# A change to a kernel

A Trainium2 kernel in raw Bass. Each change is traced through the code before it is run; then its result is given, and at the end why.

## The inputs

From the reference program:

~~~python
D_MODEL = 1024
BATCH = 1
SEQ = 256
DEPTH = 2
NORM_EPS = 1e-6
D_FF = 256 * ((8 * D_MODEL // 3 + 255) // 256)
CHUNK = 64
MIX_W = D_MODEL
M_DH = 64
M_W = MIX_W // 4
M_HEADS = M_W // M_DH
R_DH = 64
R_W = MIX_W // 4
R_HEADS = R_W // R_DH
ROPE_BASE = 10000.0
G_DH = 128
G_W = MIX_W - M_W - R_W
G_HEADS = G_W // G_DH
CONV_K = 4
IN_SIZES = (M_W, M_W, M_W, M_W, M_HEADS, M_HEADS,
            R_W, R_W, R_W, R_W,
            G_W, G_W, G_W, G_W, G_HEADS, G_HEADS)
IN_W = sum(IN_SIZES)
D_MIX = D_MODEL
GLA_HEADS = 4
GLA_WIDTH = D_MIX // 2
GLA_DV = GLA_WIDTH // GLA_HEADS
GLA_DK = GLA_DV // 2
GLA_GATE_RANK = 16
GLA_GATE_NORMALIZER = 16.0
SGU_WIDTH = D_MIX - GLA_WIDTH
SGU_GROUPS = 4
SGU_GROUP_DIM = SGU_WIDTH // SGU_GROUPS
SGU_WINDOW = 128
COL_Q = GLA_HEADS * GLA_DK
COL_K = GLA_HEADS * GLA_DK
COL_V = GLA_WIDTH
COL_R = GLA_WIDTH
COL_A = GLA_GATE_RANK
COL_SU = SGU_WIDTH
COL_SV = SGU_WIDTH
PEER_HEADS = 8
PEER_NKEYS = 128
PEER_TOPK = 16
PEER_DQ = 256
def setup_inputs(seed=0):
    out = dict(first_inputs(seed))
    for name, value in second_inputs(seed + 1).items():
        if name != "x":
            out[name + "_2"] = value
    return out
def setup_inputs(seed=0):
    import zlib
    import numpy as np
    out = dict(_drawn_inputs(seed))
    spreads = {}
    factors = {'m_i_bias': 64.0,
     'm_out_norm': 4.452,
     'r_out_norm': 4.469,
     'g_out_norm': 3.413,
     'ffn2_norm': 3.595,
     'b_gate_2': 4.482,
     'gla_norm_g_2': 7.229,
     'sgu_ln_g_2': 7.656,
     'sgu_ln_b_2': 18.335,
     'sgu_b_2': 17.37}
    for name, (base, spread) in spreads.items():
        noise = np.random.default_rng([zlib.crc32(name.encode()), seed]).standard_normal(out[name].shape)
        drawn = base * np.exp(spread * noise) if base else spread * noise
        out[name] = __import__('jax').numpy.asarray(drawn.astype(out[name].dtype))
    for name, factor in factors.items():
        out[name] = (out[name] * factor).astype(out[name].dtype)
    return out
~~~

## The kernel

This version passes the check below. Parts that the changes do not touch are left out, as marked.

~~~python
from contextlib import ExitStack
import numpy as np
import concourse.bass as bass
from concourse import mybir
F32 = mybir.dt.float32
U32 = mybir.dt.uint32
F32R = mybir.dt.float32r
F16 = mybir.dt.float16
ALU = mybir.AluOpType
ACT = mybir.ActivationFunctionType
AX_X = mybir.AxisListType.X
P = 128
D = 1024
T = 256
NB = T // P
DC = D // P
DEPTH = 2
D_FF = 2816
FT = D_FF // P
SBUF_BASE = 16512
RING = 3
SPLIT = 3
NKEYS = 128
TOPK = 16
PH = 8
HK = PH * TOPK
# ... lines 27 to 31 left out
UNITS_BODY = 12
U_FIRST = 92
POOL_LOWS = 18
EXP_AT = (19, 39, 76)
ZEROED = 16
# ... lines 37 to 43 stand in the diff
C_RET, C_COS, C_SIN, C_N1 = 0, 1024, 1088, 1152
P_FFN1, P_MIX, P_FFN2, P_Y, P_CONV = 0, 8, 16, 24, 32
# ... lines 46 to 50 left out
Q_TOK = Q_K1 + 256
Q_N = Q_TOK + 1
# ... lines 53 to 78 left out
    for part, stages in parts:
# ... lines 80 to 86 left out
def build_program(nc, x, stream, consts, consts1, levels, p1, p2, swt, wa, wgu, rows1, rows2, rows3, out):
    ctx = ExitStack()
    with ctx:
        def sem(name):
            return ctx.enter_context(nc.semaphore(name))
# ... lines 92 to 100 stand in the diff
        wsp = at("wsp", place, [P, SPLIT, 2, 1024], F32R)
        place += 4 * SPLIT * 2048
# ... lines 103 to 121 stand in the diff
        topi = at("topi", place + 1024, [P, 2 * PH, TOPK], U32)
        posi = at("posi", place + 3072, [P, PH, TOPK], U32)
# ... lines 124 to 127 left out
        pr2 = at("pr2", place, [P, DEPTH, Q_N])
        place += -(-4 * DEPTH * Q_N // 32) * 32
        st = at("st", place, [P, 32])
        moments = st[:, 24:28].rearrange("p (b s) -> p b s", b=NB)
        gmx = at("gmx", place + 128, [P, PH])
# ... lines 133 to 136 left out
        back = (back0, back1, back23[:, 0, :], back23[:, 1, :])
        assert SBUF_BASE + place + 1248 + 1024 <= nc.sbuf_usable_end and SBUF_BASE >= nc.sbuf_base
        W = [ctx.enter_context(nc.psum_tensor(f"work{i}", [P, 512], F32)) for i in range(4)]
        ACC = [ctx.enter_context(nc.psum_tensor(f"acc{i}", [P, 512], F32)) for i in range(4)]
        ident = cst[:, C_ID:C_ID + 128]
# ... lines 142 to 144 left out
        used = [0]
# ... lines 146 to 232 left out
        used[0] = mark
# ... lines 234 to 249 left out
        sq2 = area(512)
# ... lines 251 to 258 stand in the diff
        slot_loaded = [sem(f"slot_loaded{i}") for i in range(RING)]
        unit_done = sem("unit_done")
# ... lines 261 to 274 left out
        h_back = sem("h_back")
# ... lines 276 to 281 stand in the diff
        zeroed = sem("zeroed")
        scattered = sem("scattered")
        oh_equal = sem("oh_equal")
# ... lines 285 to 291 stand in the diff
        high_done = sem("high_done")
# ... lines 293 to 296 left out
        act_low = sem("act_low")
# ... lines 298 to 301 left out
        def ev(name):
            if name not in named:
                named[name] = sem(name)
            return named[name]
# ... lines 306 to 309 left out
        class Group:
            def __init__(self, part, name):
                self.k, self.j, self.u = BASE[part, name]
            def bank(self, q):
                return W[(self.k + q) % 4]
            def claim(self, pe, q, it=0):
                n = (self.k + q) // 4
                if n > 0:
                    pe.wait_ge(bank_free[(self.k + q) % 4], n + it)
            def ready(self, eng, q):
                eng.wait_ge(job_done, self.j + q + 1)
            def ready_unit(self, eng, i, it=0):
                eng.wait_ge(unit_done, self.u + i + 1 + it)
            def free(self, ins, q):
                ins.then_inc(bank_free[(self.k + q) % 4], 1)
            def freed(self, eng, q, it=0):
                eng.wait_ge(bank_free[(self.k + q) % 4], (self.k + q) // 4 + 1 + it)
            def unit(self, pe, i, it=0):
                n = self.u + i
                pe.wait_ge(low_done, n + 1 + it)
                return wsp[:, n % SPLIT, :, :]
        class Pairs(Group):
            def bank(self, c):
                return W[(self.k + c // 2) % 4][:, T * (c % 2):T * (c % 2) + T]
            def both(self, c):
                return W[(self.k + c // 2) % 4][:, :]
            def free(self, ins, c, n=1):
# ... lines 337 to 344 stand in the diff
            def __call__(self, ins):
# ... lines 346 to 348 left out
        class Splitter:
            def __init__(self, eng, high):
                self.eng, self.high, self.next = eng, high, 0
            def one(self, n, it=0, body=6):
                src, dst = ring[:, n % RING, :], wsp[:, n % SPLIT, :, :]
                if self.high:
                    self.eng.wait_ge(slot_loaded[n % RING], 16 * (n // RING + 1) + (16 * body // RING) * it)
                    if n >= SPLIT:
                        self.eng.wait_ge(unit_done, n - SPLIT + 1 + body * it)
                    self.eng.activation(dst[:, 0, :], src, ACT.Copy).then_inc(high_done, 1)
                else:
                    self.eng.wait_ge(high_done, n + 1 + body * it)
                    self.eng.tensor_tensor(dst[:, 1, :], src, dst[:, 0, :].bitcast(F32), ALU.subtract)\
                        .then_inc(low_done, 1)
            def upto(self, n):
                while self.next <= min(n, UNITS - 1):
                    self.one(self.next)
                    self.next += 1
# ... lines 367 to 381 left out
        def _(sp):
            sp.dma_start(h[:, 0, :], x[0:P, :]).then_inc(x_in[0], 16)
            sp.dma_start(h[:, 1, :], x[P:T, :]).then_inc(x_in[1], 16)
            sp.dma_start(cst[:, :], consts).then_inc(first_in, 16)
            sp.dma_start(pr1[:, :, :], p1.rearrange("l p n -> p l n")).then_inc(first_in, 16)
            for n in range(RING):
                sp.dma_start(ring[:, n, :], stream[n]).then_inc(slot_loaded[n], 16)
            def load(n, it=0, body=0):
                sp.wait_ge(low_done, n - RING + 1 + body * it)
                sp.dma_start(ring[:, n % RING, :], stream[bass.ds(it * body + n, 1)].rearrange("a p n -> p (a n)"))\
                  .then_inc(slot_loaded[n % RING], 16)
            def loads(a, b):
                rounds = (b - a) // RING
                if rounds > 1:
# ... lines 396 to 398 left out
                    a += RING * rounds
                for n in range(a, min(b, UNITS)):
# ... lines 401 to 415 stand in the diff
                U, U2, V = (Group(f"peer{l}", name) for name in ("U", "U2", "V"))
# ... lines 417 to 423 left out
                for q in range(full * UNITS_BODY, NKEYS - 2):
                    load(U.u + ahead + q)
                    if q < U_FIRST:
                        act_out(U, l, q, q)
# ... lines 428 to 434 stand in the diff
                for q in range(NKEYS - 2, NKEYS):
                    act_out(U2, l, q, q - U_FIRST)
                sp.wait_ge(unit_done, V.u)
                second_back(l, 2)
                second_back(l, 3)
# ... lines 440 to 446 stand in the diff
                with sp.Fori(0, full) as it:
                    for q in range(UNITS_BODY):
# ... lines 449 to 455 left out
            for b in range(NB):
                sp.wait_ge(ev("out_ready"), b + 1)
                sp.dma_start(out[P * b:P * b + P, :], h[:, b, :]).then_inc(stored, 16)
            sp.wait_ge(stored, 16 * NB)
        served = [0]
        def serve(pool, a, times=1):
            for _ in range(times):
                served[0] += 1
                pool.wait_ge(ev("square_ready"), served[0])
                pool.tensor_tensor(a, a, mhalf.broadcast_to(a.shape), ALU.pow).then_inc(ev("rsqrt_ready"), 1)
# ... lines 466 to 486 left out
        def _(pool):
            def load_rows(a, b):
                pool.dma_start(rows[:, 0:a.shape[0]], a.partition_broadcast(P)).then_inc(rows_in, 16)
                pool.dma_start(rows[:, 1024:1024 + b.shape[0]], b.partition_broadcast(P)).then_inc(rows_in, 16)
# ... lines 491 to 512 left out
            for l in range(DEPTH):
# ... lines 514 to 538 left out
                pool.dma_start(saved, h).then_inc(h_saved, 16)
                pool.wait_ge(h_saved, 16 * (l + 1))
                U = Group(f"peer{l}", "U")
                first = U.u + 3
                pool.wait_ge(low_done, first)
                with pool.Fori(0, POOL_LOWS // RING) as it:
                    for n in range(first, first + RING):
                        pool.wait_ge(high_done, n + 1 + RING * it)
# ... lines 547 to 553 stand in the diff
                        pool.wait_ge(scattered, ROUND * (PH * l + i))
                    for n in range(TOPK * i, TOPK * i + TOPK):
# ... lines 556 to 568 stand in the diff
        def _(pe):
            PARTS = ((0, 0), (0, 1), (1, 0))
            def busy_bank(G, q, n):
                G.claim(pe, q)
                for _ in range(n):
                    pe.matmul(G.bank(q)[:, :], lhsT=xsp[:, 0, 6, 0:128],
                              rhs=xcs[:, 4, :, :].rearrange("p s t -> p (s t)"), start=True, stop=True)
            def product_unit(G, i, out_, it=0, x=None):
                w = G.unit(pe, i, it)
                for c in range(DC):
                    if x is not None:
# ... lines 580 to 583 left out
                mm.then_inc(unit_done, 1)
            def wide_unit(G, i, out_, it=0, x=None):
# ... lines 586 to 593 left out
                mm.then_inc(unit_done, 1)
            def norm_xT(part, src, first, second, busy, between=None):
                G = Pairs(part, "xT")
                for q in range(4):
                    G.claim(pe, q)
                for _ in range(busy):
                    pe.matmul(G.both(6), lhsT=xsp[:, 0, 6, 0:128], rhs=xcs[:, 4, :, :].rearrange("p s t -> p (s t)"),
                              start=True, stop=True)
                for c in range(DC):
                    if c == 0:
                        pe.wait_ge(ev(first[0]), first[1])
                    elif c == DC // 2 and first[0] == "xs_ready":
                        pe.wait_ge(ev(first[0]), first[1] + 1)
                    pe.transpose(G.bank(c)[:, 0:128], src[:, 0, 128 * c:128 * c + 128], ident)
                if between is not None:
                    acc_claim(pe, between)
                    for _ in range(6):
                        pe.matmul(ACC[0][:, :], lhsT=xsp[:, 0, 6, 0:128],
                                  rhs=xcs[:, 4, :, :].rearrange("p s t -> p (s t)"), start=True, stop=True)
                for c in range(DC):
                    if c == 0:
                        pe.wait_ge(ev(second[0]), second[1])
                    elif c == DC // 2 and second[0] == "xs_ready":
# ... lines 617 to 632 left out
            def down_unit(G, i, act, first, last, it=0):
                w = G.unit(pe, i, it)
                for b in range(NB):
                    order = [(m, n) for n in range(2) for m in range(3)] if last else [(m, n) for m in range(3) for n in range(2)]
                    for m, n in order:
                        pa, pw = PARTS[m]
                        mm = pe.matmul(ACC[2 * b + n][:, :], lhsT=act[:, pa, 128 * b:128 * b + 128],
                                       rhs=w[:, pw, 512 * n:512 * n + 512],
                                       start=(first and m == 0), stop=(last and m == 2))
                        if last and m == 2 and n == 0:
                            mm.then_inc(ev("half_block"), 1)
                    if last and b == 0:
                        mm.then_inc(ev("first_block"), 1)
                mm.then_inc(unit_done, 1)
# ... lines 647 to 1087 left out
            def peer(part, l):
# ... lines 1089 to 1119 left out
                pe.wait_ge(ev("sel_ready"), 3 * (l + 1))
# ... lines 1121 to 1124 left out
                U2 = Group(part, "U2")
                for q in range(U_FIRST, NKEYS):
                    U2.claim(pe, q - U_FIRST)
                    product_unit(U2, q - U_FIRST, U2.bank(q - U_FIRST)[:, 0:T])
                    for g in range(groups_behind(q - 1), groups_behind(q)):
# ... lines 1130 to 1133 left out
                        slot = oh[:, g % OH_SLOTS]
# ... lines 1135 to 1138 left out
                        mm.then_inc(g_done, 1)
                G = Group(part, "V")
                pe.wait_ge(g_moved, GROUPS * (l + 1))
# ... lines 1142 to 1148 stand in the diff
                    for q in range(6):
# ... lines 1150 to 1155 stand in the diff
                mix1(f"mix1{l}", l)
                ffn(f"ffn2{l}", 3 * l + 3, (2 * l + 1) * FT)
# ... lines 1158 to 1161 left out
        def _(act):
            step = Chain(act, act_step)
            split = Splitter(act, True)
            def xsp_highs(part, name, gain, first=0, n=DC, dst=xsp):
                G = Group(part, name)
                for q in range(n):
                    c = first + q
                    G.ready(act, q)
                    act.activation(dst[:, 0, c, :], G.bank(q)[:, 0:T], ACT.Copy,
                                   scale=1.0 if gain is None else gain[:, c:c + 1]).then_inc(xsp_high, 1)
# ... lines 1172 to 1218 left out
                def gate(t, it=0):
                    G.freed(act, 2 * t, it)
                    if tiles + t >= 2:
                        act.wait_ge(prod_done, tiles + t - 1 + 2 * it)
                    act.activation(sil[:, t % 2, :], gsum[:, t % 2, :], ACT.Silu).then_inc(silu_done, 1)
# ... lines 1224 to 1481 left out
            def peer(part, l):
# ... lines 1483 to 1491 left out
                for q in range(4):
                    G.ready(act, q)
                    G.free(act.activation(sc1[:, 512 * q:512 * q + 512], G.bank(q)[:, :], ACT.Copy), q)
                G, U2 = Group(part, "U"), Group(part, "U2")
# ... lines 1496 to 1510 stand in the diff
                exponentials(0, selv[:, 0, 2, 0:HK // 2])
# ... lines 1512 to 1514 left out
                exponentials(2, selv[:, 1, 2, :])
                activate_all(EXP_AT[2], U_FIRST)
# ... lines 1517 to 1554 stand in the diff
            for l in range(DEPTH):
                ffn(f"ffn1{l}", l, P_FFN1, f"ffn2{l - 1}" if l else None, 2 * l * FT)
# ... lines 1557 to 1564 left out
        def _(dve):
            step = Chain(dve, dve_step)
            ts, tt, stt = dve.tensor_scalar, dve.tensor_tensor, dve.scalar_tensor_tensor
# ... lines 1568 to 1605 left out
            def rms(part, gain):
                rms_scale()
                for b in range(NB):
                    scaled()
                    for n in range(2):
                        s = slice(512 * n, 512 * n + 512)
                        ts(xs[:, b, s], h[:, b, s], st[:, 2 + b:3 + b], None, ALU.mult).then_inc(ev("xs_ready"), 1)
# ... lines 1613 to 1620 left out
                    dve.wait_ge(first_in, 32)
# ... lines 1622 to 1634 stand in the diff
                    hs = h[:, b, 512 * n:512 * n + 512]
# ... lines 1636 to 1643 left out
            def add_to_h(part, last, scale_acc, scale_h):
                add_block(0, last, scale_acc, scale_h)
                add_block(1, last, scale_acc, scale_h)
                h_added(dve, part)
            def ffn(part, l, gain, tiles):
# ... lines 1649 to 1665 left out
                def low(t, it=0):
                    dve.wait_ge(prod_done, tiles + t + 1 + 2 * it)
                    dve.wait_ge(act_high, tiles + t + 1 + 2 * it)
                    tt(hsp[:, t % 2, 1, :], prod[:, t % 2, :], hsp[:, t % 2, 0, :].bitcast(F32), ALU.subtract)\
                        .then_inc(act_low, 1)
# ... lines 1671 to 1686 left out
                gate_sum(FT - 1)
                split.upto(G.u + 3 * FT - 1)
# ... lines 1689 to 1695 stand in the diff
                    summed[0] += 1
                    dve.wait_ge(ev("head_sums"), summed[0])
                    ts(ss[:, b, :], ss[:, b, :], 1.0 / d, eps, ALU.mult, ALU.add).then_inc(ev("square_ready"), 1)
# ... lines 1699 to 1707 left out
            def mix1(part, l):
# ... lines 1709 to 1953 left out
                for b in range(NB):
                    summed[0] += 1
                    dve.wait_ge(ev("head_sums"), summed[0])
                    ts(ssq[:, b, :], ssq[:, b, :], 1.0 / 128, EPS1, ALU.mult, ALU.add).then_inc(ev("square_ready"), 1)
# ... lines 1958 to 1967 left out
                ins.then_inc(ev("y_ready"), 1)
# ... lines 1969 to 1975 stand in the diff
                for b in range(NB):
# ... lines 1977 to 1991 left out
                if part is None:
                    dve.memset(st[:, 31:32], 0.0).then_inc(side_free, 1)
# ... lines 1994 to 2018 left out
            def mix2(part, l):
# ... lines 2020 to 2108 left out
                dve.memset(st[:, 31:32], 0.0).then_inc(rows_free, 1)
# ... lines 2110 to 2125 left out
                dve.memset(st[:, 30:31], 0.0).then_inc(ev("y_ready"), 1)
# ... lines 2127 to 2133 stand in the diff
                step(dve.match_replace(tmp, vals[:, 0:8], src, LOWEST))
# ... lines 2135 to 2138 left out
            def peer(part, l):
                split.upto(Group(part, "tt").u + 1)
                x_lows(part, None)
                U = Group(part, "U")
# ... lines 2143 to 2183 left out
                def less_the_first(b, first, n):
                    g3 = by_head(b, first, n)
# ... lines 2186 to 2188 left out
                def gates_of(b, first, n):
                    exps[0] += 1
                    g3 = by_head(b, first, n)
# ... lines 2192 to 2199 stand in the diff
                    step(ts(spots[:, k], selv[:, 0, 0, k], 256.0, pr2[:, l, Q_TOK:Q_TOK + 1], ALU.mult, ALU.add))
# ... lines 2201 to 2212 left out
                dve.wait_ge(low_done, split.next)
# ... lines 2214 to 2219 left out
                dve.memset(st[:, 31:32], 0.0).then_inc(acc_free, 1)
# ... lines 2221 to 2251 left out
                for m in range(2):
# ... lines 2253 to 2258 stand in the diff
                S = Group(part, "selT")
# ... lines 2260 to 2267 left out
                def one_hot(g):
                    n = GROUPS * l + g
                    if g >= OH_SLOTS:
                        dve.wait_ge(g_done, n - OH_SLOTS + 1)
                    slot = oh[:, g % OH_SLOTS]
# ... lines 2273 to 2275 left out
                def gate_parts(g):
                    n = GROUPS * l + g
                    dve.wait_ge(oh_equal, n + 1)
                    slot = oh[:, g % OH_SLOTS]
# ... lines 2280 to 2289 left out
                U2 = Group(part, "U2")
# ... lines 2291 to 2302 stand in the diff
                gate(1)
# ... lines 2304 to 2307 left out
                for q in range(NKEYS - 4, NKEYS):
# ... lines 2309 to 2320 stand in the diff
                    low(j)
# ... lines 2322 to 2328 stand in the diff
            for l in range(DEPTH):
# ... lines 2330 to 2376 left out
    first = {n: u for n, (_, _, u) in BASE.items()}
    def put(part, name, a, i=0, step=1):
# ... lines 2379 to 2399 left out
        for name, at, n in (("ttk", 0, 4), ("ttv", 4, 4), ("ttq0", 8, 2), ("ttq1", 10, 2), ("ttm0", 12, 2), ("ttm1", 14, 2)):
# ... lines 2401 to 2404 left out
        for at, name in ((P_FFN1, "ffn1_norm"), (P_MIX, "mix_norm"), (P_FFN2, "ffn2_norm")):
# ... lines 2406 to 2411 left out
        gates = np.concatenate([s[4], s[5], s[14], s[15]], 1)
# ... lines 2413 to 2433 left out
    rows2 = np.stack([np.stack([v["ln_in_g_2"], v["ln_in_b_2"]])] +
                     [np.stack([v[f"ln{n}_g_2"][l], v[f"ln{n}_b_2"][l]]) for l in range(DEPTH) for n in (1, 2)])
# ... lines 2436 to 2452 left out
~~~

## The check

Each version is built for the chip and then run in the instruction-level simulator with its race detector on. The run must end, and the outputs must be finite and agree with the reference within bounds. A version can fail by a data race, a semaphore race, a deadlock, NaN or inf, wrong values, a read of memory that it has not written, or a refusal by the build. The simulator fills memory that was never written with NaN and refuses most reads of bytes that still belong to an earlier tile. The race detector takes semaphore waits and drains, with what follows from them, as order. Queue order serves between TensorE's matmuls and transposes, except in the row-tile case below; on another engine it does not order a compute instruction's write after an earlier compute instruction's read, whatever the distance. It also counts as data races, when nothing orders them, two engines on one PSUM bank and 32-partition quadrant, reads included; two matmuls from different row tiles of one tiling mode into one bank and quadrant; and two Pool instructions in which different Q7 cores both read or both write the same 16 partitions, the cores being counted from each operand's start partition. A wait on an engine's compute instruction covers its earlier compute instructions. Most reads of SBUF or PSUM bytes last written under another tensor's name are refused, padding included.

## Change 1, to the kernel above

~~~diff
--- before.py
+++ after.py
@@ -37,7 +37,20 @@
 RESTORE_AT = 40
 OH_SLOTS = 3
 GATE_SCALE = 2.0 ** 15
-GROUPS = P // 4
+FETCHED = 64
+TD = T - FETCHED
+KEPT = TD - P
+GROUPS = KEPT // 4
+HALF_K = TOPK // 2
+ROWS = PH * HALF_K
+SLOTS = 7
+ROUNDS = ROWS // SLOTS
+BY_POOL = (1, 3, 5)
+BATCH = 16
+BATCHES = ROWS // BATCH
+SEGMENTS = ((0, 2, 1), (2, 4, 2), (4, 6, 3), (6, 9, 4))
+ROW_AT = (1, 2, 4, 6, 7, 9, 11)
+USES = [len(range(s, ROWS, SLOTS)) for s in range(SLOTS)]
 ROUND = 16 * TOPK
 C_ID, C_TRI, C_ONE, C_IOTA = 0, 128, 256, 384
 C_N = C_IOTA + 128
@@ -92,9 +105,22 @@
         def at(name, place, shape, dt=F32):
             t = nc.alloc_sbuf_tensor_at(name, shape, dt, offset=SBUF_BASE + place)
             return t[tuple(slice(0, n) for n in shape)]
-        arena = at("arena", 0, [P, NKEYS * T])
+        arena = at("arena", 0, [P, NKEYS * TD])
         ysp = at("ysp", 0, [P, 2, 4, T], F32R)
         scratch = at("scratch", 0, [P, NKEYS * T])
+        place = 4 * NKEYS * TD
+        fetched = at("fetched", place, [P, SLOTS, D])
+        place += 4 * SLOTS * D
+        acts = at("acts", place, [P, 4, P])
+        place += 16 * P
+        gidx = at("gidx", place, [P, 2, HK], U32)
+        place += 8 * HK
+        fgate = at("fgate", place, [P, HK])
+        place += 4 * HK
+        coef = at("coef", place, [P, ROWS])
+        place += 4 * ROWS
+        assert place <= 4 * NKEYS * T
+        packed = fetched[:, 0, :]
         place = 4 * NKEYS * T
         ring = at("ring", place, [P, RING, 1024])
         place += 4 * RING * 1024
@@ -103,19 +129,22 @@
         xcs = at("xsp", place, [P, DC, 2, T], F32R)
         xsp = xcs.rearrange("p c s t -> p s c t")
         back23 = at("back23", place, [P, 2, T])
+        row_total = at("row_total", place + 2048, [P, D])
+        row_total2 = at("row_total2", place + 2048 + 4 * D, [P, D])
+        fold = at("fold", place + 2048 + 8 * D, [P, 192])
         place += 16384
         h = at("h", place, [P, NB, D])
         sc1 = at("scores", place, [P, 2048])
         rows = at("rows_sb", place + 8192, [P, 2048])
         oh = at("one_hots", place, [P, OH_SLOTS, 3, 2, NKEYS, 2], F16)
         selT = at("selT", place + 8192 + 4 * 1280, [P, 4, P], F16)
-        acts = at("acts", place + 8192 + 4 * 1536, [P, 4, P])
         hits = at("hits", place + 8192 + 4 * 768, [P, 2048], F16)
         topf2 = at("topf2", place + 8192 + 4 * 1792, [P, 2 * PH, TOPK, 2], F16)
         cst = at("cst", place + 16384, [P, C_N])
         iota2 = at("iota2", place + 16384 + 4 * C_TRI, [P, NKEYS, 2], F16)
         place += 16384 + 4 * C_N
         hsp = at("hsp", place, [P, 2, 2, T], F32R)
+        gsp = at("gsp", place, [P, 2, TD, 2], F32R)
         spots = at("spots", place + 2048, [P, HK], U32)
         back1 = at("back1", place + 4096, [P, T])
         topv = at("topv", place, [P, 2 * PH, TOPK])
@@ -251,8 +280,9 @@
         ssq2 = area(NB, 4)
         bst = area(NB, 6)
         bag = area(NB, 2)
+        assert used[0] <= NKEYS * TD
         qT = arena[:, 0:16 * T].rearrange("p (a t) -> p a t", a=16)
-        gates = arena[:, :].rearrange("p (j t) -> p j t", j=NKEYS)[:, :, P:T]
+        gates = arena[:, :].rearrange("p (j t) -> p j t", j=NKEYS)[:, :, P:TD]
         selv = rows[:, 0:3 * 2 * HK].rearrange("p (b s k) -> p b s k", b=NB, s=3)
         cand = rows[:, 768:1792].rearrange("p (h n) -> p h n", h=PH // 2)
         cand2 = rows[:, 1792:2048]
@@ -276,6 +306,7 @@
         saved = nc.dram_tensor("h_saved_dram", (P, NB, D), F32, kind="Internal").ap()
         second_dram = [nc.dram_tensor(f"second_dram{l}", (NKEYS * P * T, 1), F32, kind="Internal").ap() for l in range(DEPTH)]
         second_rows = [d.rearrange("(j p t) o -> j p (t o)", j=NKEYS, p=P) for d in second_dram]
+        value_rows = stream.rearrange("n p d -> (n p) d")
         row_dram = [nc.dram_tensor(f"row_dram{l}", (4, T), F32, kind="Internal").ap() for l in range(DEPTH)]
         rows_out = sem("rows_out")
         bm_in = sem("bm_in")
@@ -285,7 +316,15 @@
         oh_ready = sem("oh_ready")
         g_done = sem("g_done")
         g_moved = sem("g_moved")
-        acts_out = sem("acts_out")
+        rows_moved = sem("rows_moved")
+        gates_moved = sem("gates_moved")
+        row_in = [sem(f"row_in{i}") for i in range(SLOTS)]
+        elem_in = sem("elem_in")
+        totals_clear = sem("totals_clear")
+        row_scaled = sem("row_scaled")
+        used_dve = sem("used_dve")
+        used_pool = sem("used_pool")
+        packed_out = sem("packed_out")
         acts_slot = [sem(f"acts_slot{i}") for i in range(4)]
         back_in = [sem(f"back_in{i}") for i in range(4)]
         gated = sem("gated")
@@ -337,8 +376,11 @@
                 ins.then_inc(bank_free[(self.k + c // 2) % 4], n)
             def freed(self, eng, c):
                 eng.wait_ge(bank_free[(self.k + c // 2) % 4], (self.k + c // 2) // 4 + 1 + c % 2)
-        def spills(slot):
-            return len([j for j in range(U_FIRST, NKEYS) if j % 4 == slot])
+        SPILLS = NKEYS // 4
+        def by_dve(m):
+            return len([n for n in range(m) if n % SLOTS not in BY_POOL])
+        def by_pool(m):
+            return len([n for n in range(m) if n % SLOTS in BY_POOL])
         class Chain:
             def __init__(self, eng, semaphore):
                 self.eng, self.sem, self.n = eng, semaphore, 0
@@ -401,15 +443,12 @@
                     load(n)
             def act_out(U, l, j, q, it=0):
                 U.freed(sp, q, (UNITS_BODY // 4) * it)
-                if j < U_FIRST:
-                    sp.dma_start(second_rows[l][bass.ds(it * UNITS_BODY + j, 1)][:, :, P:T].rearrange("a p t -> p (a t)"),
-                                 arena[:, bass.ds(it * (UNITS_BODY * T) + j * T + P, P)]).then_inc(acts_out, 16)
-                else:
-                    sp.dma_start(second_rows[l][j][:, P:T], acts[:, j % 4, :]).then_inc(acts_slot[j % 4], 16)
+                sp.dma_start(second_rows[l][bass.ds(it * UNITS_BODY + j, 1)][:, :, P:T].rearrange("a p t -> p (a t)"),
+                             acts[:, j % 4, :]).then_inc(acts_slot[j % 4], 16)
             def second_back(l, j, it=0):
                 if j >= 4:
                     sp.wait_ge(gated, NKEYS * l + j - 3 + it * UNITS_BODY)
-                sp.dma_start(back[j % 4], second_rows[l][bass.ds(it * UNITS_BODY + j, 1)].rearrange("a p t -> p (a t)"))\
+                sp.dma_start(back[j % 4][:, 0:TD], second_rows[l][bass.ds(it * UNITS_BODY + j, 1)][:, :, 0:TD].rearrange("a p t -> p (a t)"))\
                   .then_inc(back_in[j % 4], 16)
             at_unit = RING
             for l in range(DEPTH):
@@ -428,7 +467,8 @@
                     else:
                         act_out(U2, l, q, q - U_FIRST)
                     if q == NKEYS - 6:
-                        sp.wait_ge(acts_out, 16 * U_FIRST * (l + 1))
+                        for s in range(4):
+                            sp.wait_ge(acts_slot[s], 16 * (SPILLS * l + 1))
                         sp.wait_ge(scattered, ROUND * PH * (l + 1))
                         second_back(l, 0)
                         second_back(l, 1)
@@ -440,7 +480,7 @@
                 load(U.u + ahead + NKEYS - 2)
                 load(U.u + ahead + NKEYS - 1)
                 for s in range(4):
-                    sp.wait_ge(acts_slot[s], 16 * (l + 1) * spills(s))
+                    sp.wait_ge(acts_slot[s], 16 * SPILLS * (l + 1))
                 for j in range(4, 7):
                     second_back(l, j)
                 full = (NKEYS - 7) // UNITS_BODY
@@ -547,7 +587,33 @@
                         dst = wsp[:, n % SPLIT, :, :]
                         pool.tensor_tensor(dst[:, 1, :], ring[:, n % RING, :], dst[:, 0, :].bitcast(F32), ALU.subtract)                            .then_inc(low_done, 1)
                 pool.wait_ge(zeroed, 16 * ZEROED * (l + 1))
+                def low_halves(a):
+                    return a.rearrange("p (h k) -> p h k", h=PH)[:, :, 0:HALF_K]
+                def high_halves(a):
+                    return a.rearrange("p (h k) -> p h k", h=PH)[:, :, HALF_K:TOPK]
+                def place_of(m):
+                    return TOPK * (m // HALF_K) + m % HALF_K
+                def fetch(m):
+                    r, k = m % SLOTS, place_of(m)
+                    if m >= SLOTS:
+                        if r in BY_POOL:
+                            pool.wait_ge(used_pool, by_pool(ROWS) * l + by_pool(m - SLOTS + 1))
+                        else:
+                            pool.wait_ge(used_dve, by_dve(ROWS) * l + by_dve(m - SLOTS + 1))
+                    pool.indirect_dma_start(out=fetched[:, r, :], out_offset=None, in_=value_rows,
+                                            in_offset=bass.IndirectOffsetOnAxis(gidx[:, 0, k:k + 1], 0))\
+                        .then_inc(row_in[r], 16)
+                def fetch_act(m):
+                    k = place_of(m)
+                    pool.indirect_dma_start(out=coef[:, m:m + 1], out_offset=None, in_=second_dram[l],
+                                            in_offset=bass.IndirectOffsetOnAxis(gidx[:, 1, k:k + 1], 0))\
+                        .then_inc(elem_in, 16)
                 for i in range(PH):
+                    if i == PH - 1:
+                        pool.wait_ge(ev("sel_ready"), 3 * (l + 1))
+                        for w in range(2):
+                            pool.dma_start(low_halves(gidx[0:64, w, :]), high_halves(gidx[64:P, w, :])).then_inc(rows_moved, 16)
+                        pool.dma_start(low_halves(fgate[0:64, :]), high_halves(fgate[64:P, :])).then_inc(gates_moved, 16)
                     if i % (PH // 2) == 0:
                         pool.wait_ge(ev("sel_ready"), 3 * l + i // (PH // 2) + 1)
                     if PH * l + i:
@@ -556,13 +622,41 @@
                         pool.indirect_dma_start(out=second_dram[l], in_=selv[:, 0, 2, n:n + 1], in_offset=None,
                                                 out_offset=bass.IndirectOffsetOnAxis(spots[:, n:n + 1], 0),
                                                 compute_op=ALU.add).then_inc(scattered, 16)
-                pool.wait_ge(scattered, ROUND * PH * (l + 1))
-                pool.wait_ge(g_done, GROUPS * (l + 1))
-                pool.wait_ge(gated, NKEYS * l + RESTORE_AT)
-                pool.dma_start(h, saved).then_inc(h_back, 16)
+                pool.wait_ge(rows_moved, 32 * (l + 1))
+                for m in range(SLOTS):
+                    fetch(m)
+                pool.wait_ge(unit_done, Group(f"peer{l}", "V").u)
+                pool.memset(row_total, 0.0)
+                pool.memset(row_total2, 0.0).then_inc(totals_clear, 1)
                 for s in range(4):
-                    pool.wait_ge(acts_slot[s], 16 * (l + 1) * spills(s))
-                load_rows(rows2[2 * l + 2, 0], rows2[2 * l + 2, 1])
+                    pool.wait_ge(acts_slot[s], 16 * SPILLS * (l + 1))
+                for m in range(BATCH):
+                    fetch_act(m)
+                more = BATCH
+                for t in range(ROUNDS):
+                    for r in range(SLOTS):
+                        m = SLOTS * t + r
+                        if r in BY_POOL:
+                            n = by_pool(ROWS) * l + by_pool(m)
+                            pool.wait_ge(row_scaled, n + 1)
+                            pool.wait_ge(totals_clear, l + 1)
+                            if n:
+                                pool.wait_ge(used_pool, n)
+                            pool.tensor_tensor(row_total2, row_total2, fetched[:, r, :], ALU.add).then_inc(used_pool, 1)
+                        if m + SLOTS < ROWS:
+                            fetch(m + SLOTS)
+                        if more < ROWS:
+                            fetch_act(more)
+                            more += 1
+                    if t == 3:
+                        pool.wait_ge(scattered, ROUND * PH * (l + 1))
+                        pool.wait_ge(g_done, GROUPS * (l + 1))
+                        pool.wait_ge(gated, NKEYS * l + RESTORE_AT)
+                        pool.dma_start(h, saved).then_inc(h_back, 16)
+                        load_rows(rows2[2 * l + 2, 0], rows2[2 * l + 2, 1])
+                pool.wait_ge(used_dve, by_dve(ROWS) * (l + 1))
+                pool.wait_ge(used_pool, by_pool(ROWS) * (l + 1))
+                pool.tensor_tensor(row_total, row_total, row_total2, ALU.add).then_inc(ev("rows_added"), 1)
                 serve(pool, moments[:, 0, 1:2])
                 serve(pool, moments[:, 1, 1:2])
         @block.tensor
@@ -1142,7 +1236,23 @@
                 def value_unit(i, first, last, it=None):
                     n = 0 if it is None else it
                     pe.wait_ge(act_low, n * 6 + (TILES + NKEYS * l + i + 1))
-                    down_unit(G, i, hsp[:, i % 2, :, :], first, last, 6 * n)
+                    w = G.unit(pe, i, 6 * n)
+                    both = gsp[:, i % 2, :, :].rearrange("p t s -> p (t s)")
+                    act = gsp[:, i % 2, :, :]
+                    for m in range(2):
+                        for n in range(2):
+                            mm = pe.matmul(ACC[2 + n][:, :], lhsT=both[:, 2 * P:2 * TD], rhs=w[:, m, 512 * n:512 * n + 512],
+                                           start=(first and m == 0), stop=(last and m == 1))
+                    if last:
+                        mm.then_inc(ev("packed_done"), 1)
+                    order = [(m, n) for n in range(2) for m in range(3)] if last else [(m, n) for m in range(3) for n in range(2)]
+                    for m, n in order:
+                        pa, pw = PARTS[m]
+                        mm = pe.matmul(ACC[n][:, :], lhsT=act[:, 0:P, pa], rhs=w[:, pw, 512 * n:512 * n + 512],
+                                       start=(first and m == 0), stop=(last and m == 2))
+                        if last and m == 2 and n == 0:
+                            mm.then_inc(ev("half_block"), 1)
+                    mm.then_inc(unit_done, 1)
                 value_unit(0, True, False)
                 value_unit(1, False, False)
                 with pe.Fori(0, 20) as it:
@@ -1150,6 +1260,13 @@
                         value_unit(2 + q, False, False, it)
                 for q in range(122, 128):
                     value_unit(q, False, q == 127)
+                pe.wait_ge(ev("rows_added"), l + 1)
+                for n in range(2):
+                    pe.wait_ge(packed_out, 2 * l + n + 1)
+                    c = slice(512 * n, 512 * n + 512)
+                    pe.matmul(ACC[2 + n][:, :], lhsT=fold[:, 64:192], rhs=row_total[:, c], start=True, stop=False)
+                    mm = pe.matmul(ACC[2 + n][:, :], lhsT=fold[:, 0:P], rhs=packed[:, c], start=False, stop=True)
+                    mm.then_inc(ev("first_block" if n else "half_block"), 1)
             pe.wait_ge(first_in, 32)
             for l in range(DEPTH):
                 ffn(f"ffn1{l}", 3 * l + 1, 2 * l * FT)
@@ -1496,15 +1613,21 @@
                 def activate(q, it=0):
                     split.one(G.u + q + 3, it, UNITS_BODY)
                     G.ready_unit(act, q, it * UNITS_BODY)
-                    G.free(act.activation(arena[:, bass.ds(it * (UNITS_BODY * T) + q * T, T)], G.bank(q)[:, 0:T], ACT.Gelu), q)
+                    if q >= 4:
+                        act.wait_ge(acts_slot[q % 4], 16 * (SPILLS * l + q // 4) + (4 * UNITS_BODY) * it)
+                    act.activation(arena[:, bass.ds(it * (UNITS_BODY * TD) + q * TD, P)], G.bank(q)[:, 0:P], ACT.Gelu)
+                    G.free(act.activation(acts[:, q % 4, :], G.bank(q)[:, P:T], ACT.Gelu), q)
                 def exponentials(n, g):
                     act.wait_ge(ev("smx_ready"), 3 * l + n + 1)
                     act.activation(g, g, ACT.Exp).then_inc(ev("smx_exp"), 1)
                 def activate_all(first, last):
                     rounds = (last - first) // UNITS_BODY
-                    with act.Fori(0, rounds) as it:
-                        for q in range(first, first + UNITS_BODY):
-                            activate(q, it)
+                    if rounds > 1:
+                        with act.Fori(0, rounds) as it:
+                            for q in range(first, first + UNITS_BODY):
+                                activate(q, it)
+                    else:
+                        rounds = 0
                     for q in range(first + rounds * UNITS_BODY, last):
                         activate(q)
                 activate_all(0, EXP_AT[0])
@@ -1517,38 +1640,53 @@
                 split.next = G.u + U_FIRST + 3
                 V = Group(part, "V")
                 def stage(j, it=0):
-                    act.wait_ge(gated, it * 6 + (NKEYS * l + j + 1))
+                    act.wait_ge(gated, it * 12 + (NKEYS * l + j + 1))
                     if j >= 2:
-                        V.ready_unit(act, j - 2, it * 6)
-                    act.activation(hsp[:, j % 2, 0, :], arena[:, bass.ds(it * (6 * T) + j * T, T)], ACT.Copy)\
+                        V.ready_unit(act, j - 2, it * 12)
+                    act.activation(gsp[:, j % 2, :, 0], arena[:, bass.ds(it * (12 * TD) + j * TD, TD)], ACT.Copy)\
                        .then_inc(act_high, 1)
+                def scale_row(m, it=0):
+                    r = m % SLOTS
+                    act.wait_ge(row_in[r], 16 * (USES[r] * l + m // SLOTS + 1) + 16 * it)
+                    act.activation(fetched[:, r, :], fetched[:, r, :], ACT.Copy, scale=coef[:, bass.ds(it * SLOTS + m, 1)])\
+                       .then_inc(row_scaled, 1)
                 for q in range(U_FIRST, NKEYS):
                     i = q - U_FIRST
                     split.upto(G.u + q + 3)
                     U2.ready_unit(act, i)
-                    if i >= 4:
-                        act.wait_ge(acts_slot[q % 4], 16 * (spills(q % 4) * l + i // 4))
-                    act.activation(arena[:, q * T:q * T + P], U2.bank(i)[:, 0:P], ACT.Gelu)
+                    act.wait_ge(acts_slot[q % 4], 16 * (SPILLS * l + q // 4))
+                    act.activation(arena[:, q * TD:q * TD + P], U2.bank(i)[:, 0:P], ACT.Gelu)
                     U2.free(act.activation(acts[:, q % 4, :], U2.bank(i)[:, P:T], ACT.Gelu), i)
                     if q == NKEYS - 2:
                         stage(0)
                     for g in range(groups_behind(q - 1), groups_behind(q)):
-                        if g == 0:
-                            act.wait_ge(acts_out, 16 * U_FIRST * (l + 1))
                         act.wait_ge(g_done, GROUPS * l + g + 1)
                         act.activation(gates[:, :, 4 * g:4 * g + 4],
                                        ACC[g % 4][:, :].rearrange("p (t j) -> p j t", t=4), ACT.Copy,
                                        scale=1.0 / GATE_SCALE).then_inc(g_moved, 1)
                 stage(1)
                 G = V
-                with act.Fori(0, 20) as it:
-                    for j in range(2, 8):
-                        stage(j, it)
-                        split.one(G.u + j + 1, it)
+                split.next = G.u + 3
+                for j in range(2, 14):
+                    stage(j)
+                    split.upto(G.u + j + 1)
+                for first, last, batches in SEGMENTS:
+                    act.wait_ge(ev("coef_ready"), BATCHES * l + batches)
+                    with act.Fori(0, last - first) as it:
+                        for j in range(12):
+                            k = 14 + 12 * first + j
+                            stage(k, it)
+                            split.one(G.u + k + 1, it, 12)
+                            if j in ROW_AT and ROW_AT.index(j) in BY_POOL:
+                                scale_row(SLOTS * first + ROW_AT.index(j), it)
                 split.next = G.u + 123
                 for j in range(122, 128):
                     stage(j)
                     split.upto(G.u + j + 1)
+                act.wait_ge(ev("packed_done"), l + 1)
+                act.wait_ge(used_dve, by_dve(ROWS) * (l + 1))
+                for n in range(2):
+                    act.activation(packed[:, 512 * n:512 * n + 512], ACC[2 + n][:, :], ACT.Copy).then_inc(packed_out, 1)
                 split.upto(G.u + 129)
                 ln_squares()
             yg = pr2[:, :, Q_GAIN:Q_GAIN + 8]
@@ -1622,13 +1760,13 @@
                 x_lows(part, gain)
             blocks = [0]
             def add_block(b, last, scale_acc, scale_h, sums=False):
-                G, i = last
+                G, i, folded = last
                 if b == 0:
                     blocks[0] += 1
                 for n in range(2):
                     if n == 0:
                         dve.wait_ge(ev("half_block"), NB * (blocks[0] - 1) + b + 1)
-                    elif b == 0:
+                    elif (b == 0) != folded:
                         dve.wait_ge(ev("first_block"), blocks[0])
                     else:
                         G.ready_unit(dve, i)
@@ -1689,7 +1827,7 @@
                 up(FT - 1)
                 low(FT - 1)
                 split.upto(G.u + 3 * FT)
-                add_to_h(part, (G, 3 * FT - 1), 0.5, 1.0)
+                add_to_h(part, (G, 3 * FT - 1, False), 0.5, 1.0)
             summed = [0]
             def head_norms(G, q, d, eps, dst, gate, buf, ss):
                 for b in range(NB):
@@ -1969,7 +2107,7 @@
                 split.upto(Group(part, "wout0").u + 4)
                 xsp_lows(part, "yT1", pr1[:, l, P_Y:P_Y + 8], 4, 4)
                 split.upto(Group(part, "wout1").u + 4)
-                add_to_h(part, (Group(part, "wout1"), 3), 1.0, 1.0)
+                add_to_h(part, (Group(part, "wout1"), 3, False), 1.0, 1.0)
             normed = [0]
             def layer_norm(n, part=None, last=None):
                 normed[0] += 1
@@ -2127,7 +2265,7 @@
                 split.upto(K.u + 21)
                 xsp_lows(part, "yT1", yg[:, l, :], 4, 4)
                 split.upto(Group(part, "wout").u + DC)
-                layer_norm(3 * l + 2, part, (Group(part, "wout"), DC - 1))
+                layer_norm(3 * l + 2, part, (Group(part, "wout"), DC - 1, False))
             def top16(vals, idx, src, tmp, between=None):
                 step(dve.max(vals[:, 0:8], src))
                 step(dve.max_index(idx[:, 0:8], vals[:, 0:8], src))
@@ -2192,8 +2330,35 @@
                     dve.wait_ge(ev("smx_exp"), exps[0])
                     step(dve.tensor_reduce(gmx[:, 0:n], g3, AX_X, ALU.add))
                     step(dve.reciprocal(gmx[:, 0:n], gmx[:, 0:n]))
-                    tt(g3, g3, gmx[:, 0:n].unsqueeze(2).broadcast_to([P, n, TOPK]), ALU.mult)\
-                        .then_inc(ev("sel_ready"), 1)
+                    by = gmx[:, 0:n].unsqueeze(2).broadcast_to([P, n, TOPK])
+                    if b:
+                        step(tt(fgate.rearrange("p (h k) -> p h k", h=n), g3, by, ALU.mult))
+                    tt(g3, g3, by, ALU.mult).then_inc(ev("sel_ready"), 1)
+                def rows_of():
+                    e = cand2[:, 0:HK]
+                    step(stt(e, selv[:, 1, 1, :], 128.0, selv[:, 1, 0, :], ALU.mult, ALU.add))
+                    step(ts(gidx[:, 0, :], e, float(P * Group(part, "V").u), None, ALU.add))
+                    step(ts(e, e, 0.5, 256.0, ALU.add, ALU.mult))
+                    step(ts(gidx[:, 1, :], e, pr2[:, l, Q_TOK:Q_TOK + 1], None, ALU.add))
+                def coefficients(b):
+                    m = slice(BATCH * b, BATCH * (b + 1))
+                    if b == 0:
+                        dve.wait_ge(gates_moved, 16 * (l + 1))
+                    dve.wait_ge(elem_in, 16 * (ROWS * l + BATCH * (b + 1)))
+                    c = coef[:, m].rearrange("p (h k) -> p h k", k=HALF_K)
+                    heads = BATCH // HALF_K
+                    g = fgate.rearrange("p (h k) -> p h k", k=TOPK)[:, heads * b:heads * (b + 1), 0:HALF_K]
+                    step(tt(c, c, g, ALU.mult))
+                    dve.memset(st[:, 31:32], 0.0).then_inc(ev("coef_ready"), 1)
+                def add_row(m, it=0):
+                    r = m % SLOTS
+                    n = by_dve(ROWS) * l + by_dve(m)
+                    per_round = SLOTS - len(BY_POOL)
+                    dve.wait_ge(row_in[r], 16 * (USES[r] * l + m // SLOTS + 1) + 16 * it)
+                    if n:
+                        dve.wait_ge(used_dve, n + per_round * it)
+                    stt(row_total, fetched[:, r, :], coef[:, bass.ds(it * SLOTS + m, 1)], row_total, ALU.mult, ALU.add)\
+                        .then_inc(used_dve, 1)
                 def spots_of(first, n):
                     k = slice(TOPK * first, TOPK * (first + n))
                     step(stt(selv[:, 0, 0, k], selv[:, 0, 1, k], 128.0, selv[:, 0, 0, k], ALU.mult, ALU.add))
@@ -2253,6 +2418,7 @@
                     low_next()
                     look_up(1, 0, PH, m, low_next)
                 less_the_first(1, 0, PH)
+                rows_of()
                 low_next(3)
                 gates_of(1, 0, PH)
                 split.upto(U.u + U_FIRST + 1)
@@ -2291,12 +2457,12 @@
                 V = Group(part, "V")
                 def gate(j, it=0):
                     dve.wait_ge(back_in[j % 4], 16 * (NKEYS // 4) * l + 16 * (j // 4 + 1) + 48 * it)
-                    a = arena[:, bass.ds(it * (12 * T) + j * T, T)]
-                    tt(a, a, back[j % 4], ALU.mult).then_inc(gated, 1)
+                    a = arena[:, bass.ds(it * (12 * TD) + j * TD, TD)]
+                    tt(a, a, back[j % 4][:, 0:TD], ALU.mult).then_inc(gated, 1)
                 def low(j, it=0):
                     dve.wait_ge(act_high, it * 12 + (TILES + NKEYS * l + j + 1))
-                    tt(hsp[:, j % 2, 1, :], arena[:, bass.ds(it * (12 * T) + j * T, T)],
-                       hsp[:, j % 2, 0, :].bitcast(F32), ALU.subtract).then_inc(act_low, 1)
+                    tt(gsp[:, j % 2, :, 1], arena[:, bass.ds(it * (12 * TD) + j * TD, TD)],
+                       gsp[:, j % 2, :, 0].bitcast(F32), ALU.subtract).then_inc(act_low, 1)
                 dve.wait_ge(g_moved, GROUPS * (l + 1))
                 gate(0)
                 split.upto(V.u - 1)
@@ -2309,12 +2475,28 @@
                     U2.freed(dve, q - U_FIRST)
                 split.upto(V.u + 2)
                 gate(2)
-                with dve.Fori(0, 10) as it:
-                    for j in range(2, 14):
-                        gate(j + 1, it)
-                        low(j, it)
-                        split.one(V.u + j + 1, it, 12)
+                for j in range(2, 14):
+                    gate(j + 1)
+                    low(j)
+                    split.upto(V.u + j + 1)
+                    if j == 4:
+                        step(dve.memset(fold, 0.0))
+                        turns = ident.rearrange("p (t s) -> p t s", s=2)
+                        step(tt(fold[:, 0:64], turns[:, :, 0], turns[:, :, 1], ALU.add))
+                        step(tt(fold[:, 128:192], ident[:, 0:64], ident[:, 64:128], ALU.add))
+                dve.wait_ge(totals_clear, l + 1)
+                for first, last, batches in SEGMENTS:
+                    coefficients(batches - 1)
+                    with dve.Fori(0, last - first) as it:
+                        for j in range(12):
+                            k = 14 + 12 * first + j
+                            gate(k + 1, it)
+                            low(k, it)
+                            split.one(V.u + k + 1, it, 12)
+                            if j in ROW_AT and ROW_AT.index(j) not in BY_POOL:
+                                add_row(SLOTS * first + ROW_AT.index(j), it)
                 split.next = V.u + 123
+                add_row(ROWS - 1)
                 for j in range(122, 128):
                     if j + 1 < NKEYS:
                         gate(j + 1)
@@ -2322,7 +2504,7 @@
                     split.upto(V.u + j + 1)
                 dve.wait_ge(h_back, 16 * (l + 1))
                 dve.memset(st[:, 31:32], 0.0).then_inc(side_free, 1)
-                layer_norm(3 * l + 3, part, (V, NKEYS - 1))
+                layer_norm(3 * l + 3, part, (V, NKEYS - 1, True))
             yg = pr2[:, :, Q_GAIN:Q_GAIN + 8]
             for b in range(NB):
                 dve.wait_ge(x_in[b], 16)
~~~

### Trace

1. Hunks in order.
- Constants: FETCHED 64, TD 192, KEPT 64, GROUPS 16, ROWS 64, SLOTS 7, ROUNDS 9, BATCH 16, BATCHES 4, four SEGMENTS.
- SBUF: `arena` shrinks; `fetched`, `acts`, `gidx`, `fgate`, `coef` follow it; `row_total`, `row_total2`, `fold` lie in the xsp bytes; `gsp` over `hsp`.
- `gates` view: P:TD.
- DRAM and semaphores: `value_rows`; `row_in`, `elem_in`, `used_dve`, `used_pool`, `row_scaled`, `packed_out` and others. `spills` becomes SPILLS = 32.
- SP: `act_out` always stores from `acts`; `second_back` loads TD columns; waits go by `acts_slot`.
- Pool: moves index halves, gathers rows and elements, adds rows, restores h midway.
- PE: packed matmuls into ACC[2], ACC[3]; fold matmuls after.
- ACT: split Gelu, `scale_row`, segments, `packed` copies.
- DVE: `folded` flag, `rows_of`, `coefficients`, `add_row`, segmented V loop.

2. Space under the arena. arena 4*128*192 = 98304; fetched 28672 gives 126976; acts 2048 gives 129024; gidx 1024 gives 130048; fgate 512 gives 130560; coef 256 gives 130816. The limit 4*128*256 = 131072 holds. In the xsp area, row_total ends at 6144, row_total2 at 10240, fold at 11008, below 16384. `gsp` takes 2*192*2*4 = 3072 bytes inside the 4096 of `hsp`. Its slot 1 overlaps `spots` from 2048: does `stage(1)` overwrite indices still in use? It waits on `gated`, which depends on `back_in`, which SP issues only after `scattered, ROUND * PH * (l + 1)`. Ordered.

3. Spilled activations. A Gelu into `acts[:, q % 4]` for q >= 4 waits `16 * (SPILLS * l + q // 4) + 48 * it`. For q = 4, l = 0, that is 16, the store of unit 0. A body of 12 units adds 3 stores per slot, 48. Segments 19..39 and 76..92 have one round and are unrolled; 39..76 has three. The counts agree.

4. Gather addresses. `rows_of` forms e = 128*j + p, then e + 128*V.u, the value row in `stream`. The second form is (e + 0.5)*256 + token = 256e + 128 + token. Partition 64 of block 1 gives 192, the first fetched token. The values stay under 2^24. Partitions 64..127 keep the low eight choices; the move hands the high eight to partitions 0..63. `rows_moved` at 32 covers both moves before the first `fetch`. The fetched rows correspond to the tokens dropped from TD.

5. Packed output. `both[:, 256:384]` gives 128 columns, high and low of tokens 128..191 alternating. `fold[:, 0:64]` sums neighbouring pairs; `fold[:, 128:192]` sums partitions r and r + 64 into output rows 64..127. Columns 64..127 are zero. The arithmetic is consistent, and `packed_out` orders the fold matmuls after the ACT reads of those banks.

6. Segment coverage. Rounds 0..8 give k = 14..121, and `range(122, 128)` finishes. Rows 0..62 lie in rounds, and `add_row(ROWS - 1)` takes 63. Coefficients: rounds 0,1 use rows 0..13 of 16; rounds 2,3 rows 14..27 of 32; 4,5 rows 28..41 of 48; the rest up to 62 of 64. Each segment has enough coefficients for its own rows.

7. First trips of the Pool loop, l = 0. `fetch(0..6)` are issued without use waits. `for m in range(BATCH): fetch_act(m)` issues elements 0..15, so `elem_in` can reach 256. DVE `coefficients(0)` waits 16*16 = 256 and passes once `gates_moved` is 16. At m = 0, `fetch(7)` waits `used_dve >= by_dve(1)` = 1, supplied by `add_row(0)` in segment 1; then `fetch_act(16)`. So element 16 is not in flight during the first wait, and that count is unambiguous. At m = 1 Pool waits `row_scaled >= 1`; ACT has `coef_ready` 1 and scales row 1. Pool adds it, `used_pool` = 1, and fetches row 8.

8. Is the second batch issued in time? Pool issues one element after each m. After m = 0..13 the elements issued are 16 + 14 = 30, namely 0..29, and `elem_in` reaches 480. The rows used by DVE in rounds 0 and 1 are 0, 2, 4, 6, 7, 9, 11, 13: `used_dve` = 8.

9. At m = 14 (t = 2, r = 0) no row addition is made by Pool. `if m + SLOTS < ROWS: fetch(m + SLOTS)` comes before `fetch_act(more)`. `fetch(21)` has r = 0 and waits `used_dve >= by_dve(15)`. Numbers 0..14 without 1, 3, 5, 8, 10, 12 are nine, so the wait is for 9: row 14 must have been added.

10. Who adds row 14? DVE `add_row` in segment (2, 4, 2), whose first statement is `coefficients(batches - 1)` = `coefficients(1)`. It waits `elem_in >= 16 * (0 + 16 * 2)` = 512. Only 480 can arrive. Elements 30 and 31 come after `fetch(21)` and `fetch(22)` in Pool's program. Could another path release it? `elem_in` is incremented only in `fetch_act` among the printed lines; `used_dve` only in `add_row`. Pool waits for DVE's row 14, DVE waits for Pool's elements 30 and 31. The cycle is closed.

11. The others in that state: ACT stands at `coef_ready >= 2`, PE soon at `act_low`, SP at `gated` or `low_done`. None increments either semaphore. The h restore at `t == 3` is never reached. The order does not depend on timing, because both waits sit in straight program order before the increments that they need.

12. Could something fail earlier? The row totals are cleared after `unit_done` reaches V.u, so the products no longer read xsp. Each `row_in` slot has one gather in flight, since a refill waits for the use. Except where `n` is 0, `row_total2` additions wait on `used_pool`, and the DVE additions on `used_dve`. `fold` is built by DVE steps after all U units. The parts of the arena layout and of the zeroing that are left out cannot be checked here. No printed line before the second segment shows a race or an illegal operand.

13. Weighing: the space and the arithmetic appear sound, but the element gathers run two short of the second batch when Pool blocks on the refill of slot 0. This is certain on every schedule in layer 0. The forecast is a deadlock between Pool at `fetch(21)` and DVE at `coefficients(1)`; a race in an unseen overlap is a weak second.

Verdict before the run: it deadlocks (chance of passing: 3 in 100).

### Result

The version deadlocked.

~~~text
DeadlockException: Deadlock detected!
simulate(): machine quiescent with 7 timeline(s) still parked — deadlock:
  Core 0: DVE waits for PL, PL waits for DVE.
  The program has branches, so an instruction said to be still to come may never run.
  Core 0: DVE is stuck at I-22991 (TensorTensor, kernel.py:2351): elem_in (Sem140) is 480 and must be >= 512. PL I-2289 (DMACopy, kernel.py:608) would add 16, but comes 3 instructions after I-2285, where PL is stuck; 97 more instructions would add to it.
  Core 0: PL is stuck at I-2285 (RegisterMove, just before kernel.py:603): used_dve (Sem143) is 8 and must be >= 9. DVE I-23057 (TensorScalarPtr, kernel.py:2360) would add 1, but comes 22 instructions after I-22991, where DVE is stuck; 29 more instructions would add to it.
  Core 0: ACT is stuck at I-16711 (RegisterMove, just after kernel.py:400): coef_ready (Sem223) is 1 and must be >= 2. DVE I-22993 (Memset, kernel.py:2352) would add 1, but comes 1 instruction after I-22991, where DVE is stuck; 6 more instructions would add to it.
  Core 0: SP is stuck at I-26413 (FusedRegOps, just before kernel.py:433): low_done (Sem156) is 555 and must be >= 556. PL I-2712 (TensorTensor, kernel.py:588) would add 1, but comes 238 instructions after I-2285, where PL is stuck; 265 more instructions would add to it.
  Core 0: PE is stuck at I-10662 (RegisterAlu, just before kernel.py:1244): act_low (Sem160) is 126 and must be >= 127. DVE I-23018 (TensorTensor, kernel.py:2464) would add 1, but comes 9 instructions after I-22991, where DVE is stuck; 109 more instructions would add to it.
~~~

## Trying a fix

Steps 8 to 10 found this: `elem_in` is 480 of 512 because Pool, at `fetch(21)`, needs `used_dve` 9 with 8 present. One element per row gives 14 per segment where `coefficients` needs 16. Elements 16 to 31 must precede `fetch(21)`, and element 32 must follow it.

~~~diff
--- before.py
+++ after.py
@@ -646,7 +646,8 @@
                         if m + SLOTS < ROWS:
                             fetch(m + SLOTS)
-                        if more < ROWS:
-                            fetch_act(more)
-                            more += 1
+                        if m % (2 * SLOTS) == 0:
+                            for _ in range(min(BATCH, ROWS - more)):
+                                fetch_act(more)
+                                more += 1
                     if t == 3:
                         pool.wait_ge(scattered, ROUND * PH * (l + 1))
~~~

Whole batches now follow `fetch(7)`, `fetch(21)` and `fetch(35)`. Each waits for a row that DVE adds after the previous `coefficients` wait, so 512, 768 and 1024 are reached and no later increment races. The hidden risk is `row_total2` at bytes 6144 to 10240 of the xsp area: `norm_xT` has busy matmuls that read `xcs[:, 4]`, bytes 8192 to 10240, likely refused in layer 1 if they run before that chunk is rewritten. Chance of passing: 46 in 100.

The patched version read memory that it had not written, or went out of bounds.

~~~text
RuntimeError: Attempt to read data for sbuf tensor xsp_59 (id: 16) accessed memory that's potentially conflicting with
  - row_total2_62 (line 106, 
~~~

### A second try, on top of the first

The first fault is gone: the deadlock no longer shows, and a fault that it hid does. The message, cut after `row_total2_62 (line 106,`, refuses a read of `xsp` bytes belonging to `row_total2`. The change placed it at 2048 + 4096 = 6144, up to 10240. A chunk of `xcs` is 2 * 256 * 4 = 2048 bytes, so `xcs[:, 4]` is 8192 to 10240, wholly inside it. The printed filler matmuls of `norm_xT` read that chunk before new activations fill it. Their `xsp[:, 0, 6, 0:128]` starts at 12288 and is clear of the totals and of `fold`. The chunk must be rewritten as `xsp` after the last use of `row_total2`, before PE goes on. No printed 4096-byte gap avoids both operands, so Pool rewrites it.

~~~diff
--- before.py
+++ after.py
@@ -659,4 +659,7 @@
                 pool.wait_ge(used_pool, by_pool(ROWS) * (l + 1))
                 pool.tensor_tensor(row_total, row_total, row_total2, ALU.add).then_inc(ev("rows_added"), 1)
+                pool.wait_ge(ev("rows_added"), 2 * l + 1)
+                pool.tensor_tensor(xcs[:, 4, :, :].rearrange("p s t -> p (s t)"), row_total[:, 0:512], row_total[:, 0:512],
+                                   ALU.subtract).then_inc(ev("rows_added"), 1)
                 serve(pool, moments[:, 0, 1:2])
                 serve(pool, moments[:, 1, 1:2])
@@ -1262,5 +1265,5 @@
                 for q in range(122, 128):
                     value_unit(q, False, q == 127)
-                pe.wait_ge(ev("rows_added"), l + 1)
+                pe.wait_ge(ev("rows_added"), 2 * l + 2)
                 for n in range(2):
                     pe.wait_ge(packed_out, 2 * l + n + 1)
~~~

Pool waits for its sum, so the rewrite follows the last read of `row_total2`, and PE's count of 2 per layer puts later filler matmuls behind it. The zeros are finite and leave through the F32R output that Pool's low halves already use. The semaphore count stays the same. What remains is an unprinted reader of another chunk, or wrong values in the packed path, which has not yet been checked to the end. Chance of passing: 66 in 100.

The patched version passed the check.

The run confirms the batches and the rewrite together, in the simulator; the patched version was not run on a chip. The deadlock is cured; zeroing gives the fillers owned bytes. As far as the printed lines show, the fillers' products are written over and never used, so the rewrite only meets the check's rule and changes no result; the batches cure the fault that a chip would meet. The cut message names no reading instruction: that the reader stands in `norm_xT` rather than in `busy_bank`, which reads the same chunk, was a guess at left-out lines. "must be rewritten" is too strong: halves at 6144 and 10240, `fold` at 12800, also avoid both operands. "14 per segment" holds for the first three segments only: in the fourth, of 21 rows, only the last six elements were left to issue. "element 32 must follow it" is too strict: Pool could also issue that element after itself waiting for `elem_in` to reach 512. Fold matmuls now wait for one more Pool instruction.

## Why change 1 failed

The deciding rule comes from the code: each wait precedes, in program order, the increment that the other engine needs. Before the change neither `elem_in` nor `used_dve` existed. A chip would hang too, since the semaphore waits themselves form the cycle.

On one shared count, an uncounted increment must come after the wait or after the counted increments; the Trainium skill, page "DMA: Bandwidth & Descriptors", states that when two DMAs in flight share one semaphore, a wait for the earlier one can pass before its data has fully landed.

The second fault's rule is the check's: most reads of bytes last written under another tensor's name are refused. Formerly, among the printed lines, only `back23`, in chunk 0, shared the xsp bytes.

The trace in hindsight. Steps 8 to 10 decided it and hold. Step 11 left SP open between `gated` and `low_done`; the message shows `low_done` at 555 of 556. Step 2 tested whether the new tensors fit the xsp area, not who still reads there, and step 12 considered only the products of the U units as readers of xsp. The busy matmuls were missed, so step 13 was wrong that the space appears sound; the first run past the deadlock refused a read there. Step 4 rested on the left-out contents of `Q_TOK`; the passing run gives no sign against it.

To carry over. When one queue interleaves a batched producer with refills that wait for the consumer, count the items issued before each blocking refill and compare them with the next batch's wait, at every batch boundary. When a new tensor borrows another's bytes, look for every later reader of the old name that runs before those bytes are written under it again, filler work included.
